# Shared-port scheduling cost, later bias table, norm epsilon step off POOL, and a reworked output epilogue with the final gain pre-scaled

A Trainium2 kernel in Tile, reviewed for correctness before it was run.

## The reference

~~~python
import jax, jax.numpy as jnp
from jax import lax
import numpy as np
D_MODEL = 1024
BATCH = 1
SEQ = 512
DEPTH = 1
CHUNK = 64
Q_BLOCK = 128
EPS = 1e-6
MLA_HEADS = 8
MLA_NOPE = 64
MLA_ROPE = 32
MLA_V = 64
MLA_Q_RANK = 384
MLA_KV_RANK = 256
ROPE_BASE = 10000.0
MLA_WIDTH = MLA_HEADS * MLA_V
DSA_HEADS = 8
DSA_HEAD_DIM = 64
DSA_WIDTH = DSA_HEADS * DSA_HEAD_DIM
IDX_HEADS = 8
IDX_DIM = 32
TOPK_MAX = 256
REL_BUCKETS = 32
REL_MAX_DIST = 128
IN_SPLITS = (MLA_Q_RANK, MLA_KV_RANK, MLA_ROPE, MLA_WIDTH,
             DSA_WIDTH, DSA_WIDTH, DSA_WIDTH, DSA_WIDTH,
             IDX_HEADS * IDX_DIM, IDX_DIM, IDX_HEADS,
             D_MODEL, D_MODEL)
IN_TOTAL = sum(IN_SPLITS)
kernel_name = 'hybrid_mla_dsa_gated_parallel'
def rmsnorm(x, g):
    xf = x.astype(jnp.float32)
    y = xf * lax.rsqrt(jnp.mean(xf * xf, axis=-1, keepdims=True) + EPS)
    return (y * g.astype(jnp.float32)).astype(x.dtype)
def rope(x, pos):
    half = x.shape[-1] // 2
    freqs = ROPE_BASE ** (-jnp.arange(half, dtype=jnp.float32) / half)
    ang = pos.astype(jnp.float32)[:, None] * freqs[None, :]
    cos = jnp.cos(ang)[None, :, None, :].astype(x.dtype)
    sin = jnp.sin(ang)[None, :, None, :].astype(x.dtype)
    x1, x2 = x[..., :half], x[..., half:]
    return jnp.concatenate([x1 * cos - x2 * sin, x1 * sin + x2 * cos], axis=-1)
def t5_bucket(rel):
    nb = REL_BUCKETS // 2
    max_exact = nb // 2
    ret = (rel > 0).astype(jnp.int32) * nb
    n = jnp.abs(rel)
    nf = jnp.maximum(n, 1).astype(jnp.float32)
    large = max_exact + (jnp.log(nf / max_exact) / np.log(REL_MAX_DIST / max_exact)
                         * (nb - max_exact)).astype(jnp.int32)
    large = jnp.minimum(large, nb - 1)
    return ret + jnp.where(n < max_exact, n, large)
def to_blocks(a):
    return jnp.moveaxis(a.reshape((a.shape[0], -1, Q_BLOCK) + a.shape[2:]), 1, 0)
def from_blocks(a):
    a = jnp.moveaxis(a, 0, 1)
    return a.reshape((a.shape[0], -1) + a.shape[3:])
def mla_attention(q_nope, q_pe, k_nope, k_pe, v, pos):
    scale = (MLA_NOPE + MLA_ROPE) ** -0.5
    key_chunk = pos // CHUNK
    def block(args):
        qn, qp, qpos = args
        logits = (jnp.einsum('bqhd,bkhd->bhqk', qn, k_nope)
                  + jnp.einsum('bqhr,bkr->bhqk', qp, k_pe))
        logits = logits.astype(jnp.float32) * scale
        mask = key_chunk[None, :] <= (qpos // CHUNK)[:, None]
        logits = jnp.where(mask[None, None], logits, -jnp.inf)
        p = jax.nn.softmax(logits, axis=-1).astype(v.dtype)
        return jnp.einsum('bhqk,bkhd->bqhd', p, v)
    out = lax.map(block, (to_blocks(q_nope), to_blocks(q_pe), pos.reshape(-1, Q_BLOCK)))
    return from_blocks(out)
def dsa_attention(q, k, v, q_idx, k_idx, w_idx, rel_bias, pos, topk):
    scale = DSA_HEAD_DIM ** -0.5
    key_chunk = pos // CHUNK
    gather = jax.vmap(lambda src, ids: src[ids])
    def block(args):
        qb, qi, wi, qpos = args
        qchunk = qpos // CHUNK
        s = jnp.einsum('bqhd,bkd->bqhk', qi, k_idx).astype(jnp.float32) * (IDX_DIM ** -0.5)
        score = jnp.einsum('bqhk,bqh->bqk', jax.nn.relu(s),
                           wi.astype(jnp.float32) * (IDX_HEADS ** -0.5))
        admissible = key_chunk[None, :] <= qchunk[:, None]
        score = jnp.where(admissible[None], score, -jnp.inf)
        _, idx = lax.top_k(score, topk)
        valid = (idx // CHUNK) <= qchunk[None, :, None]
        k_sel = gather(k, idx)
        v_sel = gather(v, idx)
        logits = jnp.einsum('bqhd,bqkhd->bhqk', qb, k_sel).astype(jnp.float32) * scale
        bias = rel_bias[t5_bucket(idx - qpos[None, :, None])]
        logits = logits + jnp.transpose(bias, (0, 3, 1, 2)).astype(jnp.float32)
        logits = jnp.where(valid[:, None], logits, -jnp.inf)
        p = jax.nn.softmax(logits, axis=-1).astype(v.dtype)
        return jnp.einsum('bhqk,bqkhd->bqhd', p, v_sel)
    out = lax.map(block, (to_blocks(q), to_blocks(q_idx), to_blocks(w_idx),
                          pos.reshape(-1, Q_BLOCK)))
    return from_blocks(out)
def setup_inputs(seed: int = 0) -> dict:
    key = jax.random.key(seed)
    ks = jax.random.split(key, 13)
    def dense(k, shape):
        return jax.random.normal(k, shape, jnp.float32) * shape[-2] ** -0.5
    def gain(k, shape):
        return 1.0 + 0.05 * jax.random.normal(k, shape, jnp.float32)
    return {
        'x': jax.random.normal(ks[0], (BATCH, SEQ, D_MODEL), jnp.float32),
        'norm_g': gain(ks[1], (DEPTH, D_MODEL)),
        'w_in': dense(ks[2], (DEPTH, D_MODEL, IN_TOTAL)),
        'g_q_lat': gain(ks[3], (DEPTH, MLA_Q_RANK)),
        'w_uq': dense(ks[4], (DEPTH, MLA_Q_RANK, MLA_HEADS * (MLA_NOPE + MLA_ROPE))),
        'g_kv_lat': gain(ks[5], (DEPTH, MLA_KV_RANK)),
        'w_ukv': dense(ks[6], (DEPTH, MLA_KV_RANK, MLA_HEADS * (MLA_NOPE + MLA_V))),
        'w_o_a': dense(ks[7], (DEPTH, MLA_WIDTH, D_MODEL)),
        'w_o_b': dense(ks[8], (DEPTH, DSA_WIDTH, D_MODEL)),
        'w_out': dense(ks[9], (DEPTH, D_MODEL, D_MODEL)),
        'rel_bias': 0.5 * jax.random.normal(ks[10], (REL_BUCKETS, DSA_HEADS), jnp.float32),
        'final_g': gain(ks[11], (D_MODEL,)),
    }
def reference(x, norm_g, w_in, g_q_lat, w_uq, g_kv_lat, w_ukv, w_o_a, w_o_b, w_out,
              rel_bias, final_g):
    B, S, _ = x.shape
    pos = jnp.arange(S, dtype=jnp.int32)
    topk = min(TOPK_MAX, S // 4)
    cuts = np.cumsum(IN_SPLITS)[:-1].tolist()
    for l in range(DEPTH):
        h = rmsnorm(x, norm_g[l])
        (q_lat, c_kv, k_rope, z_a, q_b, k_b, v_b, z_b,
         q_idx, k_idx, w_idx, gate_a, gate_b) = jnp.split(h @ w_in[l], cuts, axis=-1)
        q = (rmsnorm(q_lat, g_q_lat[l]) @ w_uq[l]).reshape(B, S, MLA_HEADS, MLA_NOPE + MLA_ROPE)
        q_nope, q_pe = q[..., :MLA_NOPE], rope(q[..., MLA_NOPE:], pos)
        kv = (rmsnorm(c_kv, g_kv_lat[l]) @ w_ukv[l]).reshape(B, S, MLA_HEADS, MLA_NOPE + MLA_V)
        k_nope, v_a = kv[..., :MLA_NOPE], kv[..., MLA_NOPE:]
        k_pe = rope(k_rope[:, :, None, :], pos)[:, :, 0, :]
        y_a = mla_attention(q_nope, q_pe, k_nope, k_pe, v_a, pos).reshape(B, S, MLA_WIDTH)
        y_a = y_a * jax.nn.silu(z_a)
        y_b = dsa_attention(q_b.reshape(B, S, DSA_HEADS, DSA_HEAD_DIM),
                            k_b.reshape(B, S, DSA_HEADS, DSA_HEAD_DIM),
                            v_b.reshape(B, S, DSA_HEADS, DSA_HEAD_DIM),
                            q_idx.reshape(B, S, IDX_HEADS, IDX_DIM), k_idx, w_idx,
                            rel_bias, pos, topk).reshape(B, S, DSA_WIDTH)
        y_b = y_b * jax.nn.silu(z_b)
        merged = (jax.nn.sigmoid(gate_a) * (y_a @ w_o_a[l])
                  + jax.nn.sigmoid(gate_b) * (y_b @ w_o_b[l]))
        x = x + merged @ w_out[l]
    return rmsnorm(x, final_g)
_drawn_inputs = setup_inputs
def setup_inputs(seed=0):
    import zlib
    import numpy as np
    out = dict(_drawn_inputs(seed))
    spreads = {}
    factors = {'norm_g': 4.559, 'g_q_lat': 8.0, 'g_kv_lat': 8.0, 'rel_bias': 3.131}
    for name, (base, spread) in spreads.items():
        noise = np.random.default_rng([zlib.crc32(name.encode()), seed]).standard_normal(out[name].shape)
        drawn = base * np.exp(spread * noise) if base else spread * noise
        out[name] = __import__('jax').numpy.asarray(drawn.astype(out[name].dtype))
    for name, factor in factors.items():
        out[name] = (out[name] * factor).astype(out[name].dtype)
    return out
~~~

## The kernel before

This version passed the check below.

Parts that the change does not touch are left out, as marked.

~~~python
import math
import random
from contextlib import ExitStack
import numpy as np
import concourse.bass as bass
import concourse.tile as tile
from concourse import mybir
from concourse._compat import with_exitstack
F32 = mybir.dt.float32
F32R = mybir.dt.float32r
BF16 = mybir.dt.bfloat16
AF = mybir.ActivationFunctionType
ALU = mybir.AluOpType
AX = mybir.AxisListType
ET = mybir.EngineType
P = 128
S = 512
D = 1024
NK = D // P
NT = S // P
QR, KVR, RD, NOPE, VD, HD = 384, 256, 32, 64, 64, 64
NH = 8
MW = NH * VD
CHUNK = 64
TOPK = 128
EPS = 1e-6
OFF_Q, OFF_KV, OFF_KR, OFF_ZA, OFF_QB, OFF_KB, OFF_VB, OFF_ZB = 0, 384, 640, 672, 1184, 1696, 2208, 2720
OFF_QI, OFF_KI, OFF_WI, OFF_GA, OFF_GB = 3232, 3488, 3520, 3528, 4552
NREL = 640
MASK = -1e30
FILL = -3.0e38
MARK = -3.4e38
NSLOT = 73
NRAW = 4
# ... lines 35 to 53 left out
class View:
    def __init__(self, buf, ap):
        self.buf, self.ap = buf, ap
    def __getitem__(self, idx):
        return View(self.buf, self.ap[idx])
    @property
    def f(self):
        return View(self.buf, self.ap.bitcast(F32))
    def re(self, pattern, **kw):
        return View(self.buf, self.ap.rearrange(pattern, **kw))
    @property
    def n(self):
# ... lines 66 to 68 left out
        return n
class Step:
    abias = 0.0
    late = 0.0
    moves = 0.0
    pair = False
# ... lines 75 to 83 left out
class Pool_:
    def __init__(self, bufs, fresh=None):
        self.free = list(bufs)
        self.used = {}
        self.fresh = fresh
    def give(self, req):
        if not self.free or (req.cap is not None and self.used.get(req.cls, 0) >= req.cap):
            return None
        self.free.sort(key=lambda b: max(b.w, b.r))
        self.used[req.cls] = self.used.get(req.cls, 0) + 1
        b = self.free.pop(0)
        b.cls = req.cls
        b.home = self
        if self.fresh:
            b.tile, b.written = self.fresh(b, req.cls), False
        return b
def put(*bufs):
    for b in bufs:
        b.home.used[b.cls] -= 1
        b.home.free.append(b)
class Thread:
    def __init__(self, gen, prio):
        self.gen, self.prio, self.req, self.alive, self.off = gen, prio, None, True, 0.0
class Flow:
    @staticmethod
    def lat(src, dst):
        if src == dst or src == "SP" or src is None:
            return 0.0
        if dst == "PE":
            return 0.26
        return {"PE": 0.2, "ACT": 0.15, "DVE": 0.16, "POOL": 0.08}[src]
    def __init__(self):
        self.free = {"PE": 0.6, "ACT": 0.73, "DVE": 0.93, "POOL": 0.73, "SP": 0.73}
        self.hw, self.dma = 0.73, 0.0
        self.pbias = PEARLY
        self.port = 0.0
        self.threads = []
    def spawn(self, gen, prio):
        t = Thread(gen, prio)
        self.threads.append(t)
        self.advance(t, None)
        return t
    def advance(self, t, value):
        t.off = JITTER * DRAWN.random()
        try:
            t.req = t.gen.send(value)
        except StopIteration:
            t.alive = False
            self.threads.remove(t)
    def start(self, step, eng):
        s = 0.0
        for b in step.ins:
            if not b.written and b not in step.outs:
                return math.inf
            s = max(s, b.w + (RAW_LAG.get(eng, 0.0) if b.by == eng else self.lat(b.by, eng)))
            if b.bank and eng != "PE":
                for e, r in b.reads.items():
                    if e != eng:
                        s = max(s, r + self.lat(e, eng))
        for b in step.outs:
            if not eng == b.by == "SP":
                s = max(s, b.w + self.lat(b.by, eng))
            for e, r in b.reads.items():
                s = max(s, r + self.lat(e, eng))
        self.due = max(self.free[eng], s + SETTLE.get(eng, 0.0))
        s = max(s, self.free[eng])
        return max(s, self.port) if self.shares(step, eng) else s
    @staticmethod
    def shares(step, eng):
        return step.pair if eng == "DVE" else eng == "POOL" and bool(step.ins) and not step.moves
    def run(self, stop=None):
        while self.threads:
            if stop and stop():
                return
            moved = False
            for t in sorted(self.threads, key=lambda t: t.prio):
                if isinstance(t.req, Get):
                    b = t.req.pool.give(t.req)
                    if b is not None:
                        self.advance(t, b)
                        moved = True
                elif isinstance(t.req, Until) and t.req.cond():
                    self.advance(t, None)
                    moved = True
            if moved:
                continue
            best = None
            for t in self.threads:
                if isinstance(t.req, Step):
                    for i, (eng, dur, emit) in enumerate(t.req.options):
                        s = self.start(t.req, eng)
                        key = (max(s, self.due) + BIAS * t.prio + t.off + YIELD * self.shares(t.req, eng) * (eng == "POOL"), t.prio)
                        if len(t.req.options) > 1:
                            fin = s + dur + {"POOL": self.pbias if t.req.pbias is None else t.req.pbias, "ACT": t.req.abias}.get(eng, 0.0)
                            cand = (fin, s, eng, dur, emit, key)
                        else:
                            cand = (0.0, s, eng, dur, emit, key)
                        if i == 0 or cand[0] < mine[0]:
                            mine = cand
                    if best is None or mine[5] < best[1][5]:
                        best = (t, mine)
            if best is None or best[1][1] == math.inf:
                raise RuntimeError("stuck: " + "; ".join(f"{t.gen.__name__}@{t.gen.gi_frame.f_lineno} {type(t.req).__name__} {getattr(t.req, 'cls', '')}" for t in self.threads))
            t, (_, s, eng, dur, emit, _) = best
            emit()
            step = t.req
            if eng == "SP":
                self.free["SP"] = s + 0.05
                self.hw = max(self.hw, s) + (0.65 if step.ins and step.outs else 0.475)
                self.dma = max(self.dma, self.hw + 0.65) + dur
                end = self.dma + (2.2 if step.ins and step.outs else 1.25 if s < 3.0 else 1.0) + step.late
            else:
                self.free[eng] = end = s + dur
                if self.shares(step, eng):
                    self.port = end
                if step.moves:
                    self.dma = max(self.dma, end + (1.0 if eng == "POOL" else 0.8)) + step.moves
                    end = self.dma + (1.25 if s < 3.0 else 1.0)
            for b in step.ins:
                b.r = b.reads[eng] = max(b.r, end)
                if isinstance(b, Part):
                    b.whole.r = b.whole.reads[eng] = max(b.whole.r, end)
            for b in step.outs:
                b.w = max(b.w, end)
                b.written, b.by = True, eng
                if isinstance(b, Part):
                    b.whole.w, b.whole.written, b.whole.by = max(b.whole.w, end), True, eng
            self.advance(t, None)
RAW_LAG = {"DVE": 0.125, "POOL": 0.1, "ACT": 0.1}
PEARLY = -0.5
BIAS = 0.004
SETTLE = {}
YIELD = 0.15
JITTER = 0
SEED = 1
DRAWN = random.Random(SEED)
TC_ARGS = {}
@with_exitstack
def tile_block(ctx: ExitStack, tc: tile.TileContext, a: dict, out: bass.AP, bias_dram: bass.AP):
    nc = tc.nc
    const = ctx.enter_context(tc.tile_pool(name="const", bufs=1))
    psum = ctx.enter_context(tc.tile_pool(name="psum", bufs=1, space=bass.MemoryType.PSUM))
    flow = Flow()
    run, spawn = flow.run, flow.spawn
    ctx.enter_context(tc.manual_schedule(engines={ET.PE, ET.DVE, ET.Activation, ET.Pool, ET.SP}))
    def fixed(name, shape, dt=F32):
        return Buf(const.tile(shape, dt, name=name), name)
    slots = ctx.enter_context(tc.tile_pool(name="slots", bufs=1, reuse_waits="tile"))
    rounded = {"w", "wo", "xg", "h", "qs", "th", "lat", "op", "qpe", "ph", "last", "vv", "ys", "mg", "oh", "hs"}
    uid = [0]
    def fresh(b, cls):
        uid[0] += 1
        return slots.tile([P, S], F32R if cls in rounded else F32, tag=b.name, name=f"{b.name}_{cls}{uid[0]}", bufs=1)
    SB = Pool_([Buf(None, f"s{i}") for i in range(NSLOT)], fresh)
    RAW = Pool_([fixed(f"raw{i}", [P, 1024]) for i in range(NRAW)])
    VV = Pool_([fixed(f"vv{i}", [P, 4, NT, P], F32R) for i in range(2)])
    QHI = Pool_([fixed(f"qhi{i}", [P, S], F32R) for i in range(4)])
    SMALL = Pool_([fixed(f"sm{i}", [P, 8]) for i in range(16)])
    PS = Pool_([Buf(psum.tile([P, 512], F32, name=f"ps{i}"), f"ps{i}") for i in range(8)])
    ps_bufs = set(id(b) for b in PS.free)
    for b in PS.free:
        b.bank = True
    def in_ps(v):
        return id(v.buf) in ps_bufs
# ... lines 248 to 251 left out
    def sc(x):
        return x.ap if isinstance(x, View) else x
    def bufs(*vs):
        return [v.buf for v in vs if isinstance(v, View)]
    def act_opt(dst, src, func=AF.Copy, scale=None, bias=None, accum=None):
        t = (0.05 if in_ps(src) else 0.1) + 0.00083 * src.n + ((0.18 if in_ps(src) else 0.09) if accum is not None else 0) + (0.09 if isinstance(scale, View) else 0)
        def emit():
            if func == AF.Copy and scale is None:
                nc.scalar.copy(dst.ap, src.ap)
            else:
                kw = {}
                if scale is not None:
                    kw["scale"] = sc(scale)
                if bias is not None:
                    kw["bias"] = sc(bias)
                if accum is not None:
                    kw["accum_out"] = sc(accum)
                nc.scalar.activation(dst.ap, src.ap, func, **kw)
        return ("ACT", t, emit)
    def act(dst, src, func=AF.Copy, scale=None, bias=None, accum=None):
        step = Step([act_opt(dst, src, func, scale, bias, accum)], bufs(dst, accum), bufs(src, scale, bias))
        step.count = 2 if accum is not None else 1
        return step
    def rounded_by_dve(dst, src):
        step = Step([("DVE", 0.1 + 0.00052 * src.n, lambda: nc.vector.tensor_copy(dst.ap, src.ap))], bufs(dst), bufs(src))
        step.pair = True
        return step
    def soon(step):
        step.pbias = 0.0
        return step
    def tt(dst, x, y, op, engs=("DVE",)):
        opts = []
        for e in engs:
            if e == "DVE":
                opts.append(("DVE", 0.07 + 0.00104 * x.n, lambda: nc.vector.tensor_tensor(dst.ap, x.ap, y.ap, op=op)))
            else:
                opts.append(("POOL", 0.15 + 0.0021 * x.n, lambda: nc.gpsimd.tensor_tensor(dst.ap, x.ap, y.ap, op=op)))
        step = Step(opts, bufs(dst), bufs(x, y))
        step.pair = not (in_ps(x) or in_ps(y))
        return step
    BOTH = ("DVE", "POOL")
    def stt(dst, x, s, y, op0, op1):
        step = Step([("DVE", (0.13 if isinstance(s, View) else 0.07) + 0.00104 * x.n,
                      lambda: nc.vector.scalar_tensor_tensor(dst.ap, x.ap, sc(s), y.ap, op0=op0, op1=op1))],
                    bufs(dst), bufs(x, s, y))
        step.pair = not (in_ps(x) or in_ps(y))
        return step
    def ts(dst, x, s1, s2, op0, op1=None):
        t = 0.1 + (0.00104 if in_ps(x) else 0.00052) * x.n
        kw = {} if op1 is None else {"op1": op1}
        step = Step([("DVE", t, lambda: nc.vector.tensor_scalar(dst.ap, x.ap, sc(s1), s2, op0, **kw))],
                    bufs(dst), bufs(x, s1))
        step.pair = not in_ps(x) and x.n > 8
        return step
    def scale_by(dst, x, s, engs=BOTH):
        opts = []
        for e in engs:
            if e == "DVE":
                t = 0.1 + (0.00104 if in_ps(x) else 0.00052) * x.n
                opts.append((e, t, lambda: nc.vector.tensor_scalar(dst.ap, x.ap, s.ap, None, ALU.mult)))
            elif e == "POOL":
                opts.append((e, 0.25 + 0.00083 * x.n,
                             lambda: nc.gpsimd.tensor_scalar(dst.ap, x.ap, s.ap, 1.0, ALU.mult, ALU.mult)))
            else:
                opts.append(act_opt(dst, x, AF.Copy, s))
        step = Step(opts, bufs(dst), bufs(x, s))
        step.pair = not in_ps(x)
        return step
    def small_pow(dst, src, mul):
        yield Step([("POOL", 0.17, lambda: nc.gpsimd.tensor_scalar(dst.ap, src.ap, mul, EPS, ALU.mult, ALU.add))],
                   bufs(dst), bufs(src))
        yield power(dst)
    def power(dst):
        w = dst.n
        return Step([("POOL", 0.3 + 0.17 * w,
                      lambda: nc.gpsimd.tensor_tensor(dst.ap, dst.ap, neghalf.tile[:, :w], op=ALU.pow))],
                    bufs(dst), bufs(dst))
    def lo_part(lo, x, hi, engs=BOTH):
        return tt(lo, x, hi.f, ALU.subtract, ("DVE",) if in_ps(x) else engs)
    def split_scaled(hi, lo, x, c):
        yield act(hi, x, AF.Copy, scale=c)
        yield stt(lo, x, c, hi.f, ALU.mult, ALU.subtract)
    def pe(time, outs, ins, emit, count=1):
        step = Step([("PE", time, emit)], bufs(*outs), bufs(*ins))
        step.count = count
        return step
    def stream(n):
        return max(0.0148 + n / 2400, 0.109) - 0.0015 * (n == 256)
    def mm(ps, pairs, start, stop, more=False):
        def emit():
# ... lines 342 to 347 left out
    def cut(pair, sl):
        return pair[0][:, sl], pair[1][:, sl]
    def turn(parts):
        def emit():
            for d, s in parts:
                nc.tensor.transpose(d.ap, s.ap, ident.tile)
        return pe(0.109 * len(parts), [d for d, _ in parts], [s for _, s in parts] + [ident.all], emit, len(parts))
    def dma(dst, src):
        d, s = (v.ap if isinstance(v, View) else v for v in (dst, src))
        n = 4
        for x in (dst.ap if isinstance(dst, View) else src.ap).shape:
            n *= x
        return Step([("SP", n / 360000.0, lambda: nc.sync.dma_start(d, s))], bufs(dst), bufs(src))
    def pool_dma(dst, src):
        s = src.ap if isinstance(src, View) else src
        step = Step([("POOL", 1.03, lambda: nc.gpsimd.dma_start(dst.ap, s))], bufs(dst), bufs(src))
        step.moves = 4.0 * dst.n * dst.ap.shape[0] / 360000
        yield step
    def act_dma(dst, src):
        step = Step([("ACT", 0.06, lambda: nc.scalar.dma_start(dst.ap, src))], bufs(dst), [])
        step.moves = 4.0 * dst.n * dst.ap.shape[0] / 360000
        return step
    def act_dma_out(dst, src):
        step = Step([("ACT", 0.06, lambda: nc.scalar.dma_start(dst, src.ap))], [], bufs(src))
        step.moves = 4.0 * src.n * src.ap.shape[0] / 360000
        return step
    def backward(v):
        a = v.ap
        (row, col) = a.ap
        return View(v.buf, bass.AP(a.tensor, a.offset + (col[1] - 1) * col[0], [row, [-col[0], col[1]]]))
    def pool_dma_out(dst, src):
        step = Step([("POOL", 1.03, lambda: nc.gpsimd.dma_start(dst, src.ap))], [], bufs(src))
        step.moves = 4.0 * src.n * src.ap.shape[0] / 360000
        yield step
    def memset(eng, v, value):
        n = {"DVE": 0.01, "POOL": 0.03}[eng] + 0.0005 * v.n
        e = nc.vector if eng == "DVE" else nc.gpsimd
        return Step([(eng, n, lambda: e.memset(v.ap, value))], bufs(v), [])
    ident = fixed("ident", [P, P])
    normg = fixed("normg", [P, NK])
    glat = fixed("glat", [P, 5])
    ropec = fixed("ropec", [P, S])
    ropes = fixed("ropes", [P, S])
    neghalf = fixed("neghalf", [P, 8])
    widx = fixed("widx", [P, NT, 8])
    kpe = [fixed(f"kpe{c}", [68, S], F32R) for c in "hl"]
    mask = [fixed(f"mask{i}", [P, P * (i + 1)]) for i in range(NT)]
    junk = fixed("junk", [P, S])
    warm = fixed("warm", [P, 8])
    zero = fixed("zero", [P, P // 2])
# ... lines 398 to 401 left out
    TOK = [slice(t * P, (t + 1) * P) for t in range(NT)]
    LO, HI = slice(0, 256), slice(256, 512)
    SCORED = slice(P, S)
    SWAP = [(k + 16) % 32 for k in range(32)]
    done = set()
    def is_done(*keys):
        return Until(lambda: all(k in done for k in keys))
    def setup():
        rq = yield slot("er")
        yield act_dma(rq.all.f[:, :256], a["w_qi"][0][:, :256])
        eraw["q", 0] = rq.all.f[:, :256], True
        yield memset("DVE", zero.all, 0.0)
        yield memset("DVE", neghalf.all, -0.5)
        yield act(warm.all, neghalf.all, AF.Exp)
    def warm_up():
        ps = yield bank("pv")
        z = zero.tile.bitcast(BF16)
        for _ in range(NWARM):
            yield pe(0.43, [ps.all], [zero.all], lambda: nc.tensor.matmul(
                ps.tile.rearrange("p (a b) -> p a b", b=P), z, z.rearrange("p (a b) -> p a b", a=1).to_broadcast([P, NT, P]), start=True, stop=True))
        put(ps)
    def setup_pool():
        yield memset("POOL", mask[0].all, 0.0)
        yield memset("POOL", mask[0][0:64, 64:128], MASK)
        yield Until(lambda: 3 in xt)
        yield from pool_dma(ident.all, a["ident"])
# ... lines 428 to 439 left out
        put(raw, rounded_)
        done.add("rope")
    FIRST = -1
    xt, eraw, xg, ewq, ewkv, eql, hT = {}, {}, {}, {}, {}, {}, {}
    def loads():
        for kp in range(4):
            for kk in range(2):
# ... lines 447 to 504 left out
    rbc = []
    def split_w(raw, w, dst, key, cls="w", cap=None, release=False, early=False):
        hi = yield slot(cls, cap)
        lo = yield slot(cls, cap)
# ... lines 509 to 660 left out
    def take_kx(raw, users):
        kx = yield bank("pv")
        for t in range(1, NT):
            yield ts(widx[:, t, :], raw[t].all.f[:, 320:328], NH ** -0.5, None, ALU.mult)
        yield turn([(kx[:64, TOK[t]], raw[t].all.f[:, 256:320]) for t in range(NT)])
        users[0] -= 1
        if not users[0]:
            put(*raw)
        k = yield slot("qs")
# ... lines 670 to 679 left out
        put(kr)
        done.add("kpe")
    score_users = [NT - 1]
    def scores(i):
        n = P * (i + 1)
        work = mask[i]
        for h in range(NH):
            yield Until(lambda: h in qs and ks)
            ps = yield bank("lg")
            yield pe(0.005 + n / 2400, [ps.all], [qs[h].all, ks[0].all], lambda: nc.tensor.matmul(
                ps.tile[:, :n], qs[h].tile[:96, TOK[i]], ks[0].tile[:96, :n], start=True, stop=True))
            yield act(ps[:, :n], ps[:, :n], AF.Relu, scale=RD ** -0.5)
            w = widx[:, i, h : h + 1]
            if h == 0:
                yield ts(work.all, ps[:, :n], w, 0.0, ALU.mult, ALU.add)
            else:
                yield stt(work.all, ps[:, :n], w, work.all, ALU.mult, ALU.add)
            put(ps)
        yield memset("POOL", work[0:64, n - 64 : n], FILL)
        score_users[0] -= 1
        if score_users[0] == 0:
            put(*qs.values(), *ks)
        flow.spawn(topk(i), PTOPK)
    def topk(i):
        n = P * (i + 1)
        work = mask[i]
        for r in range(TOPK // 8):
            m8 = yield Get(SMALL)
            t = 0.07 + 0.00104 * n
            yield Step([("DVE", t, lambda: nc.vector.max(m8.tile, work.tile))], [m8], [work])
            yield Step([("DVE", t + 0.068, lambda: nc.vector.match_replace(work.tile, m8.tile, work.tile, MARK))], [work], [m8])
            put(m8)
        yield ts(work.all, work.all, MARK, MASK, ALU.not_equal, ALU.mult)
        done.add(("mask", i))
        if i == NT - 1:
            flow.pbias = LATE
    def bias_table():
        yield is_done("loads")
        yield from pool_dma(rb.all, a["rel_bias"])
        yield act(rbs.all, rb.all)
        yield tt(rbs[32:64, :], rb[32:64, :], rbs[32:64, :].f, ALU.subtract)
        oh = []
        for c in range(2):
            raw = yield slot("raw")
            yield from pool_dma(raw.all[:64, :320], a["onehot"][:, 320 * c : 320 * c + 320])
            oh.append((yield slot("oh")))
            yield act(oh[c].all[:64, :320], raw.all[:64, :320])
            put(raw)
        toep = yield slot("tmp", TCAP)
        toep2 = yield slot("tmp", TCAP)
        for tp, o, c0, c1 in ((toep, oh[0], 0, 320), (toep2, oh[1], 320, 640)):
            ps = yield bank("pv")
            yield pe(0.14, [ps.all], [rbs.all, o.all], lambda: nc.tensor.matmul(
                ps.tile[:NH, :320], rbs.tile, o.tile[:64, :320], start=True, stop=True))
            yield act(tp.all.f[:NH, : c1 - c0], backward(ps[:NH, : c1 - c0]))
            put(ps)
            yield from pool_dma_out(bass.AP(bias_dram.tensor, NREL - c1, [[NREL, NH], [1, c1 - c0]]), tp.all.f[:NH, : c1 - c0])
        put(*oh, toep, toep2)
        done.add("bias")
    jobs = []
    sums_due = [SUMS_AT]
    class Job:
        def __init__(self, src, widths, body, cls="w", cap=None, prep=None):
            self.src, self.widths, self.body, self.raw, self.parts, self.cls, self.cap = src, widths, body, None, {}, cls, cap or WCAP
            self.prep = prep
            jobs.append(self)
    def fetcher():
        yield is_done("loads")
        for job in jobs:
            raw = yield Get(RAW)
# ... lines 750 to 754 left out
    def splitter():
        for job in jobs:
            yield Until(lambda: job.raw is not None)
            if job.prep:
                if job.body:
                    yield from job.prep(job)
                else:
                    spawn(job.prep(job), 9)
                continue
            for p, w in enumerate(job.widths):
                o = sum(job.widths[:p])
# ... lines 766 to 770 left out
    def whole(pair):
        return pair[0].all, pair[1].all
    def proj(name, c, take, prio):
        def body(job):
            yield Until(lambda: 0 in job.parts and 0 in hT)
# ... lines 776 to 814 left out
    def proj2(first, second):
# ... lines 816 to 866 left out
        Job(a[second[0]][second[1]], [512, 512], body, prep=prep)
    def seven(times, part, c11, c21, c12, c22, end):
        sums = set()
        def take(key, step, release=None):
            yield step
            if release:
# ... lines 873 to 907 left out
    def values2():
# ... lines 909 to 957 left out
        def body(job):
            out = []
            for _ in range(4):
                out.append((yield slot("pair")))
            def end():
                for half in range(2):
                    spawn(take(half, out[2 * half : 2 * half + 2]), 8)
# ... lines 965 to 1085 left out
    SC_A = (NOPE + RD) ** -0.5
# ... lines 1087 to 1161 left out
    LAST = Pool_([])
    LOCK = Pool_([Buf(None, "lock")])
# ... lines 1164 to 1173 left out
    ya, yb = {}, {}
    def attend(br, h, probs, ready, prio):
        y = (ya if br == "a" else yb)
        j, b = divmod(h, 2)
# ... lines 1178 to 1220 left out
        done.add((br, h))
    def normalise(probs, total, summed, ready, engs, bias):
        yield Until(lambda: len(summed) == NT)
        yield Step([("DVE", 0.08, lambda: nc.vector.reciprocal(total.tile[:, 4:8], total.tile[:, 0:4]))], [total], [total])
# ... lines 1225 to 1364 left out
    left1, left2, left3, left4, base = {}, {}, {}, {}, {}
    def split_m(x, n, dst, key):
        hi = yield slot("mg")
        lo = yield slot("mg")
# ... lines 1369 to 1422 left out
    def w_pair(first, second):
        x, y = first, second
        return bass.AP(x.tensor, x.offset, [x.ap[0], [y.offset - x.offset, 2], x.ap[1]])
    def split_b(raw, key, last):
        hi = yield slot("wo", 32)
        lo = yield slot("wo", 32)
        yield act(hi.all, raw)
        yield soon(lo_part(lo.all, raw, hi.all))
        if last:
            put(raw.buf)
        right[key] = (hi, lo)
    def out_job(product, c):
        h, g = {1: (0, 0), 2: (0, 1), 3: (1, 1), 4: (0, 1), 6: (0, 0)}.get(product, (0, 0))
        def prep(job):
# ... lines 1437 to 1440 left out
            elif product in (5, 7):
                t = yield slot("wsum")
                yield soon(tt(t.all.f, raw[1], raw[0], ALU.subtract, BOTH))
                put(job.raw)
                yield from split_b(t.all.f, (product, c), product == 5)
                if product == 7:
                    sums[c] = t
            else:
                for i in range(2):
                    yield Until(lambda: 2 * c + i in sums)
                    t = sums[2 * c + i].all.f
                    yield soon(tt(t, raw[i], t, ALU.add if product == 6 else ALU.subtract, BOTH))
                    if i == 1:
                        put(job.raw)
# ... lines 1455 to 1458 left out
            src = w_pair(w_block(1, 0, c), w_block(1, 1, c))
        else:
            src = a["w_out"][4 * h + 2 * g + c]
        Job(src, [512, 512], None, prep=prep)
    xr, fg = {}, {}
    def final_loads():
        yield Until(lambda: 0 in left3)
        for t in range(NT):
            for half in range(2):
                x = yield slot("xr")
                yield dma(x.all.f, a["x"][TOK[t], half * 512 : (half + 1) * 512])
                xr[t, half] = x
        for half in range(2):
            f = yield slot("fg")
            yield dma(f.all.f, a["final_g"][half * 512 : (half + 1) * 512].partition_broadcast(P))
            fg[half] = f
        done.add("final")
    ssf = [fixed(f"ssf{t}", [P, 4]) for t in range(NT)]
    rg = {}
    def finish(t, half, c0, c1, ps, nth, last, keep=False):
        r = xr[t, half].all.f[:, c0:c1]
        yield stt(r, ps[:, c0:c1], 0.5, r, ALU.mult, ALU.add)
        if not keep:
            put(ps)
        done.add(("read", t, nth))
        if last:
            yield Until(lambda: t in begun)
            rs = begun[t]
            step = Step([("DVE", 0.16 + 0.00104 * r.n, lambda: nc.vector.tensor_tensor_reduce(
                junk.tile[:, : r.n], r.ap, r.ap, op0=ALU.mult, op1=ALU.add, scale=1.0, scalar=rs.tile[:, 1:2],
                accum_out=rs.tile[:, 0:1]))], [junk, rs], bufs(r) + [rs])
            step.count = 2
            yield step
            done.add(("sum", t))
        else:
            spawn(square(t, r, nth), 0)
        if half == 0 and t != 1:
            return
        if (t, half) not in rg:
            rg[t, half] = yield slot("rg")
        yield stt(rg[t, half].all.f[:, c0:c1], r, D ** 0.5, fg[half].all.f[:, c0:c1], ALU.mult, ALU.mult)
        done.add(("g", t, nth))
    def square(t, r, nth):
        yield act(junk[:, : r.n], r, AF.Square, accum=ssf[t][:, nth : nth + 1])
        done.add(("sq", t, nth))
    begun = {}
    def scale_out(t, count):
        rs = yield Get(SMALL)
        yield Until(lambda: ("sq", t, 0) in done and ("sq", t, 1) in done)
        more = int(count == 3)
        yield ts(rs[:, more : more + 1], ssf[t][:, 0:1], ssf[t][:, 1:2], D * EPS, ALU.add, ALU.add)
        if more and t == 1:
            begun[t] = rs
            yield is_done(("sum", t))
        elif more:
            yield is_done(("sq", t, 2))
            yield tt(rs[:, 0:1], rs[:, 1:2], ssf[t][:, 2:3], ALU.add)
        yield power(rs[:, 0:1])
        if t != 1:
            x = xr[t, 0].all.f
            yield ts(rs[:, 2:3], rs[:, 0:1], D ** 0.5, None, ALU.mult)
            yield stt(x, x, rs[:, 2:3], fg[0].all.f, ALU.mult, ALU.mult)
            yield dma(out[TOK[t], 0:512], x)
        yield Until(lambda: all(("g", t, i) in done for i in range(int(t != 1), count)))
        for half, engs in ((0, ("DVE",)), (1, ("ACT",))):
            if half == 0 and t != 1:
                continue
            x = rg[t, half].all.f
            yield scale_by(x, x, rs[:, 0:1], engs)
            dst = out[TOK[t], half * 512 : (half + 1) * 512]
            yield act_dma_out(dst, x) if half and t == 1 else dma(dst, x)
    def product(n, banks, left, cols, more=False):
        for k in range(4):
            yield Until(lambda: k in left and (n, k) in right)
            for i in range(2):
                x = cut(left[k], slice(cols + i * P, cols + i * P + P))
                yield mm3(banks[i].all, x, whole(right[n, k]), k == 0 and not more, k == 3, more)
            put(*right[n, k])
    def z_parts(z, i):
        return [(z[1], 0, 256), (z[2], 256, 512)] if i else [(z[0], 0, 512)]
    def output():
        x, w, y, z, v = [], [], [], [], []
# ... lines 1541 to 1543 left out
        def keep_half(ps, dst, i, release):
            s = yield slot("part")
            yield act(s.all.f, ps.all, AF.Copy, scale=0.5)
            if release:
                put(ps)
# ... lines 1549 to 1557 left out
        for i in range(2):
            spawn(keep_half(w[i], seven, i, True), 0)
        for k in range(4):
            put(*left1[k])
        yield Until(lambda: len(one) == 2)
        yield from product(2, x, left2, 0, True)
        yield is_done("final")
        for i in range(2):
            spawn(finish(i, 0, 0, 512, x[i], 0, False), 0)
        yield from get_banks(y)
        yield from product(6, y, left3, 0)
        def partial(i):
            u2, u3 = one[i].all.f, seven[i].all.f
            yield stt(u2, y[i].all, 0.5, u2, ALU.mult, ALU.add)
            put(y[i])
            yield soon(tt(u3, u3, u2, ALU.add, BOTH))
            for t, half, u in ((2 + i, 1, u3), (2 + i, 0, u3), (i, 1, u2)):
                r = xr[t, half].all.f
                yield soon(tt(r, r, u, ALU.add, BOTH))
                done.add(("sum", t, half))
            put(one[i], seven[i])
        for i in range(2):
# ... lines 1580 to 1582 left out
        for k in range(4):
            yield Until(lambda: k in left3 and (5, k) in right)
            for i in range(2):
                x = cut(left3[k], slice(256 + i * P, 256 + i * P + P))
                for ps, c0, c1 in z_parts(z, i):
                    yield mm3(ps[:, c0:c1], x, cut(right[5, k], slice(c0, c1)), k == 0, k == 3)
            put(*right[5, k])
# ... lines 1590 to 1612 left out
    for item in QUEUE.split():
# ... lines 1614 to 1627 left out
        elif kind == "sb":
            dsa_jobs(int(n), how)
        elif kind == "ou":
            out_job(*outs.pop(0))
    for m in range(2 * NK):
        branch_out("ab"[m // NK], m % NK)
        for _ in range(OUT_AT.count(m)):
            out_job(*outs.pop(0))
    for o in outs:
        out_job(*o)
    spawn(setup(), 0)
    spawn(loads(), 0)
    spawn(warm_up(), 0)
    spawn(setup_pool(), PSET)
# ... lines 1642 to 1666 left out
PSQ = 2.0
PSET = 0.0
NORM = ('DVE', 'POOL', 'ACT')
NORM_ABIAS = -0.4
NORM_B = ('DVE', 'ACT')
NORM_BIAS = 0
NWARM = 9
XAT = 3
QPOOL = 1
PHCAP = 4
WCAP = 8
TCAP = 5
PTOPK = 18.0
PSCORE = 13.0
PFILL = 14.0
PHEAD = 6.0
OUT_AT = (0, 2, 4, 8, 10, 11, 13)
ORDER = [0,1,2,3]
QUEUE = 'ga0 ga1 pe ma0 va0 ga2 za0 ma1 va1 ga3 za1 ma2 ga4 za2 ma3 ga5 za3 sb0 zb0 ga6 ga7 sb1 VB GB0 GB1 sb2 zb1 GB2 GB3 sb3 zb2 GB4 GB5 ou zb3 gb6 ou gb7 ou'
LATE = 1.5
PSUMS = 4.0
PCAP = 9
NHELD = 4
SUMS_AT = ('a', 6)
AWAY = (0, 1, 2, 3, 4, 5, 6, 7)
def _shape_constants():
    half = RD // 2
    freqs = (np.float32(10000.0) ** (-np.arange(half, dtype=np.float32) / np.float32(half))).astype(np.float32)
    ang = np.arange(S, dtype=np.float32)[:, None] * freqs[None, :]
    cos, sin = np.cos(ang).T.astype(np.float32), np.sin(ang).T.astype(np.float32)
    ropec = np.tile(np.concatenate([cos, cos], 0), (4, 1))
    ropes = np.tile(np.concatenate([-sin, sin], 0), (4, 1))
    rel = np.arange(-511, NREL - 511)
    n = np.abs(rel)
    nf = np.maximum(n, 1).astype(np.float32)
    large = 8 + (np.log(nf / np.float32(8)) / np.float32(np.log(16)) * np.float32(8)).astype(np.int32)
    bucket = (rel > 0) * 16 + np.where(n < 8, n, np.minimum(large, 15))
    onehot = (np.arange(32)[:, None] == bucket[None, :]).astype(np.float32)
# ... lines 1705 to 1746 left out
def kernel(**inputs):
# ... lines 1748 to 1751 left out
    aps = {k: nc.dram_tensor(k, v.shape, F32, kind="ExternalInput").ap() for k, v in arrays.items()}
    out = nc.dram_tensor("out", (S, D), F32, kind="ExternalOutput").ap()
    bias_dram = nc.dram_tensor("bias_scratch", (NH, P, NREL), F32, kind="Internal").ap()
# ... lines 1755 to 1759 left out
~~~

## The change

The change refines the build-time list scheduler: alternating between DVE and POOL on their shared port now carries a cost, and POOL-issued DMAs get new time estimates. It moves the small multiply-add before the inverse square root in `small_pow` from POOL to ACT or DVE, and it starts the bias table only after the first MLA head. In the epilogue, `final_g` is multiplied once by `D ** 0.5`. Every finished piece is multiplied by its gain into an `rg` buffer ahead of time, so only one per-row scaling remains before each output DMA.

~~~diff
--- before.py
+++ after.py
@@ -115,9 +115,9 @@
     def __init__(self):
         self.free = {"PE": 0.6, "ACT": 0.73, "DVE": 0.93, "POOL": 0.73, "SP": 0.73}
         self.hw, self.dma = 0.73, 0.0
         self.pbias = PEARLY
-        self.port = 0.0
+        self.port, self.holder = 0.0, None
         self.threads = []
     def spawn(self, gen, prio):
         t = Thread(gen, prio)
         self.threads.append(t)
@@ -171,9 +171,10 @@
             for t in self.threads:
                 if isinstance(t.req, Step):
                     for i, (eng, dur, emit) in enumerate(t.req.options):
                         s = self.start(t.req, eng)
-                        key = (max(s, self.due) + BIAS * t.prio + t.off + YIELD * self.shares(t.req, eng) * (eng == "POOL"), t.prio)
+                        change = SWITCH * (self.shares(t.req, eng) and eng != self.holder and s < self.port + 0.01)
+                        key = (max(s, self.due) + change + BIAS * t.prio + t.off + YIELD * self.shares(t.req, eng) * (eng == "POOL"), t.prio)
                         if len(t.req.options) > 1:
                             fin = s + dur + {"POOL": self.pbias if t.req.pbias is None else t.req.pbias, "ACT": t.req.abias}.get(eng, 0.0)
                             cand = (fin, s, eng, dur, emit, key)
                         else:
@@ -194,12 +195,12 @@
                 end = self.dma + (2.2 if step.ins and step.outs else 1.25 if s < 3.0 else 1.0) + step.late
             else:
                 self.free[eng] = end = s + dur
                 if self.shares(step, eng):
-                    self.port = end
+                    self.port, self.holder = end, eng
                 if step.moves:
                     self.dma = max(self.dma, end + (1.0 if eng == "POOL" else 0.8)) + step.moves
-                    end = self.dma + (1.25 if s < 3.0 else 1.0)
+                    end = self.dma + (1.25 if s < 3.0 else 1.0) + step.late
             for b in step.ins:
                 b.r = b.reads[eng] = max(b.r, end)
                 if isinstance(b, Part):
                     b.whole.r = b.whole.reads[eng] = max(b.whole.r, end)
@@ -213,8 +214,9 @@
 PEARLY = -0.5
 BIAS = 0.004
 SETTLE = {}
 YIELD = 0.15
+SWITCH = 0.1
 JITTER = 0
 SEED = 1
 DRAWN = random.Random(SEED)
 TC_ARGS = {}
@@ -317,9 +319,10 @@
         step = Step(opts, bufs(dst), bufs(x, s))
         step.pair = not in_ps(x)
         return step
     def small_pow(dst, src, mul):
-        yield Step([("POOL", 0.17, lambda: nc.gpsimd.tensor_scalar(dst.ap, src.ap, mul, EPS, ALU.mult, ALU.add))],
+        yield Step([("ACT", 0.1, lambda: nc.scalar.activation(dst.ap, src.ap, AF.Copy, scale=mul, bias=EPS)),
+                    ("DVE", 0.1, lambda: nc.vector.tensor_scalar(dst.ap, src.ap, mul, EPS, ALU.mult, ALU.add))],
                    bufs(dst), bufs(src))
         yield power(dst)
     def power(dst):
         w = dst.n
@@ -359,9 +362,10 @@
             n *= x
         return Step([("SP", n / 360000.0, lambda: nc.sync.dma_start(d, s))], bufs(dst), bufs(src))
     def pool_dma(dst, src):
         s = src.ap if isinstance(src, View) else src
-        step = Step([("POOL", 1.03, lambda: nc.gpsimd.dma_start(dst.ap, s))], bufs(dst), bufs(src))
+        step = Step([("POOL", 0.53, lambda: nc.gpsimd.dma_start(dst.ap, s))], bufs(dst), bufs(src))
+        step.late = 0.0 if isinstance(src, View) else 2.5
         step.moves = 4.0 * dst.n * dst.ap.shape[0] / 360000
         yield step
     def act_dma(dst, src):
         step = Step([("ACT", 0.06, lambda: nc.scalar.dma_start(dst.ap, src))], bufs(dst), [])
@@ -375,9 +379,9 @@
         a = v.ap
         (row, col) = a.ap
         return View(v.buf, bass.AP(a.tensor, a.offset + (col[1] - 1) * col[0], [row, [-col[0], col[1]]]))
     def pool_dma_out(dst, src):
-        step = Step([("POOL", 1.03, lambda: nc.gpsimd.dma_start(dst, src.ap))], [], bufs(src))
+        step = Step([("POOL", 0.53, lambda: nc.gpsimd.dma_start(dst, src.ap))], [], bufs(src))
         step.moves = 4.0 * src.n * src.ap.shape[0] / 360000
         yield step
     def memset(eng, v, value):
         n = {"DVE": 0.01, "POOL": 0.03}[eng] + 0.0005 * v.n
@@ -713,9 +717,9 @@
         done.add(("mask", i))
         if i == NT - 1:
             flow.pbias = LATE
     def bias_table():
-        yield is_done("loads")
+        yield is_done("loads", BIAS_AT)
         yield from pool_dma(rb.all, a["rel_bias"])
         yield act(rbs.all, rb.all)
         yield tt(rbs[32:64, :], rb[32:64, :], rbs[32:64, :].f, ALU.subtract)
         oh = []
@@ -1470,34 +1474,35 @@
                 xr[t, half] = x
         for half in range(2):
             f = yield slot("fg")
             yield dma(f.all.f, a["final_g"][half * 512 : (half + 1) * 512].partition_broadcast(P))
+            yield act(f.all.f, f.all.f, AF.Copy, scale=D ** 0.5)
             fg[half] = f
         done.add("final")
     ssf = [fixed(f"ssf{t}", [P, 4]) for t in range(NT)]
     rg = {}
     def finish(t, half, c0, c1, ps, nth, last, keep=False):
         r = xr[t, half].all.f[:, c0:c1]
+        if (t, half) not in rg:
+            rg[t, half] = yield slot("rg")
+        y = rg[t, half].all.f[:, c0:c1]
         yield stt(r, ps[:, c0:c1], 0.5, r, ALU.mult, ALU.add)
         if not keep:
             put(ps)
         done.add(("read", t, nth))
         if last:
             yield Until(lambda: t in begun)
             rs = begun[t]
             step = Step([("DVE", 0.16 + 0.00104 * r.n, lambda: nc.vector.tensor_tensor_reduce(
-                junk.tile[:, : r.n], r.ap, r.ap, op0=ALU.mult, op1=ALU.add, scale=1.0, scalar=rs.tile[:, 1:2],
-                accum_out=rs.tile[:, 0:1]))], [junk, rs], bufs(r) + [rs])
+                y.ap, r.ap, r.ap, op0=ALU.mult, op1=ALU.add, scale=1.0, scalar=rs.tile[:, 1:2],
+                accum_out=rs.tile[:, 0:1]))], bufs(y) + [rs], bufs(r) + [rs])
             step.count = 2
+            step.pair = True
             yield step
             done.add(("sum", t))
         else:
             spawn(square(t, r, nth), 0)
-        if half == 0 and t != 1:
-            return
-        if (t, half) not in rg:
-            rg[t, half] = yield slot("rg")
-        yield stt(rg[t, half].all.f[:, c0:c1], r, D ** 0.5, fg[half].all.f[:, c0:c1], ALU.mult, ALU.mult)
+        yield soon(tt(y, r, fg[half].all.f[:, c0:c1], ALU.mult, ("DVE",) if last or t == 1 and half else BOTH))
         done.add(("g", t, nth))
     def square(t, r, nth):
         yield act(junk[:, : r.n], r, AF.Square, accum=ssf[t][:, nth : nth + 1])
         done.add(("sq", t, nth))
@@ -1513,17 +1518,10 @@
         elif more:
             yield is_done(("sq", t, 2))
             yield tt(rs[:, 0:1], rs[:, 1:2], ssf[t][:, 2:3], ALU.add)
         yield power(rs[:, 0:1])
-        if t != 1:
-            x = xr[t, 0].all.f
-            yield ts(rs[:, 2:3], rs[:, 0:1], D ** 0.5, None, ALU.mult)
-            yield stt(x, x, rs[:, 2:3], fg[0].all.f, ALU.mult, ALU.mult)
-            yield dma(out[TOK[t], 0:512], x)
-        yield Until(lambda: all(("g", t, i) in done for i in range(int(t != 1), count)))
-        for half, engs in ((0, ("DVE",)), (1, ("ACT",))):
-            if half == 0 and t != 1:
-                continue
+        yield Until(lambda: all(("g", t, i) in done for i in range(count)))
+        for half, engs in ((0, ("DVE",) if t == 1 else ("ACT",) if t == 0 else ("ACT", "DVE")), (1, ("ACT",))):
             x = rg[t, half].all.f
             yield scale_by(x, x, rs[:, 0:1], engs)
             dst = out[TOK[t], half * 512 : (half + 1) * 512]
             yield act_dma_out(dst, x) if half and t == 1 else dma(dst, x)
@@ -1685,8 +1683,9 @@
 QUEUE = 'ga0 ga1 pe ma0 va0 ga2 za0 ma1 va1 ga3 za1 ma2 ga4 za2 ma3 ga5 za3 sb0 zb0 ga6 ga7 sb1 VB GB0 GB1 sb2 zb1 GB2 GB3 sb3 zb2 GB4 GB5 ou zb3 gb6 ou gb7 ou'
 LATE = 1.5
 PSUMS = 4.0
 PCAP = 9
+BIAS_AT = ('a', 0)
 NHELD = 4
 SUMS_AT = ('a', 6)
 AWAY = (0, 1, 2, 3, 4, 5, 6, 7)
 def _shape_constants():
~~~

## The check

The check is the build for the chip, then a run in the instruction-level simulator with its race detector on. The run must end, and the outputs must be finite and agree with the reference within bounds. The ways it can end:

A. it passes
B. a data race: two accesses to the same memory (SBUF, PSUM or DRAM) that nothing orders, a PSUM bank conflict among them
C. a semaphore race: a wait that different increments can meet, or an increment or clear that is not ordered with a wait and can change what the wait sees
D. deadlock or hang: instructions wait on each other for ever, whether the build finds the cycle, the simulator stops, or the run times out
E. NaN or inf turns up in an output or on the way
F. wrong values: finite, but they differ from the reference by more than the check allows
G. a read of memory that was never written or still holds another tile's data, or an access out of bounds
H. the build refuses the kernel: no space, an operand or instruction that the hardware rules do not allow, or a check of the builder such as low-precision accumulation
I. the chip stops the program with an error

## The review, before the run

**Scheduler cost.** `change = SWITCH * (...)` only alters the key that picks the next step. `start` still requires `b.written` for inputs that are not also outputs of the step, and Tile still derives the semaphores from the emitted order. `step.late` has a class default of 0.0, so `act_dma` and `pool_dma_out` steps are safe.

**`small_pow`.** ACT computes `scale=mul, bias=EPS` under Copy with immediates. The Trainium skill's "ScalarE: Activation LUTs" gives exactly func(scale·in+bias). The DVE option uses the old arithmetic. `power(dst)` on POOL depends on `dst`. A small build risk remains if the builder dislikes a float bias on Copy.

**`bias_table`.** It now waits for `("loads", ('a', 0))`. `attend` adds `(br, h)` to `done`, and MLA does not use the T5 bias, so no cycle is visible. It takes two `raw`, two `oh` and two `tmp` slots later than before. Slot starvation is possible but unlikely with 73 slots.

**`fg` scaling.** The DMA is followed by an in-place ACT copy with scale 32, and only then is `fg[half]` assigned. Readers come after `is_done("final")`. r·(32·g)·rs equals the old product, so numerics hold.

**`scale_out`.** It now waits for `("g", t, i)` for every i in `range(count)`. Every `finish` now adds its `g`, because the early return is gone. The counts match.

**`tensor_tensor_reduce` output.** It writes `y` as scratch, then `tt` overwrites `y` on DVE. This is write-after-write on tracked bytes, so it is safe. The POOL option of `tt` has only SBUF operands.

**`rg` allocation: the place that deserves the least trust.** `finish` now begins with
`if (t, half) not in rg: rg[t, half] = yield slot("rg")`, followed by `y = rg[t, half].all.f[:, c0:c1]`.
This is a test, a suspension, then a store. `spawn` calls `advance(t, None)`, which runs a new thread only to its first yield, and that is now this request. The slot is handed out later, in `run`.

Two threads on the same `(t, half)` do exist. `z_parts(z, 1)` returns `[(z[1], 0, 256), (z[2], 256, 512)]`, so one half-row of output is finished in two column pieces. `scale_out` confirms it with `count == 3`, including a branch for `t != 1` that adds `ssf[t][:, 2:3]`.

Product 5 completes both z pieces in the same k loop. It appears to feed block (3, 1) with `keep=True`, before another product accumulates onto the same banks. The spawning lines are not shown, but a loop over `z_parts` would spawn both `finish` threads with no scheduler pass between them.

In that case:
1. Thread 1 tests, finds no key and requests a slot.
2. Thread 2 tests, finds no key and requests a slot.
3. In one pass of `run`, thread 1 gets slot A and binds `y` to A[:, 0:256].
4. Thread 2 gets slot B, replaces `rg[3, 1]` and binds `y` to B[:, 256:512].
5. Both add their `g`, and `scale_out` reads `rg[3, 1].all.f`, which is B over 512 columns.

Columns 0:256 of B were never written as this tile. The slot was very probably used before, so those bytes belong to an earlier tile. `Buf.written` covers the whole buffer, so the scheduler cannot see it.

The old code requested the slot only after the `stt` step. The first thread obtained its slot before the second thread's `stt` was picked, so the second found the key. The final (1, 1) pieces are probably spawned apart, since the split lets the first half finish while the second still multiplies.

If the hidden loop yields between the two spawns, the hazard may close and the rest looks sound.

**Capacity.** `rg` grows from 5 to 8 slots late in the kernel, when weight slots are being returned, so it should fit.

A 33%, B 2%, C 1%, D 5%, E 5%, F 3%, G 48%, H 3%, I 0%

Forecast: G.

## The result

The version read memory that it had not written, or went out of bounds.

~~~text
RuntimeError: Attempt to read data for sbuf tensor s16_rg763_4675 (id: 818) accessed memory that's potentially conflicting with
  - s16_wsum619_3929 (line 238, id: 674)
~~~

## The repair

A later version passed the same check. Against the failing version:

~~~diff
--- before.py
+++ after.py
@@ -1477,19 +1477,21 @@
             yield dma(f.all.f, a["final_g"][half * 512 : (half + 1) * 512].partition_broadcast(P))
             yield act(f.all.f, f.all.f, AF.Copy, scale=D ** 0.5)
             fg[half] = f
         done.add("final")
     ssf = [fixed(f"ssf{t}", [P, 4]) for t in range(NT)]
     rg = {}
     def finish(t, half, c0, c1, ps, nth, last, keep=False):
         r = xr[t, half].all.f[:, c0:c1]
         if (t, half) not in rg:
+            rg[t, half] = None
             rg[t, half] = yield slot("rg")
+        yield Until(lambda: rg[t, half] is not None)
         y = rg[t, half].all.f[:, c0:c1]
         yield stt(r, ps[:, c0:c1], 0.5, r, ALU.mult, ALU.add)
         if not keep:
             put(ps)
         done.add(("read", t, nth))
         if last:
             yield Until(lambda: t in begun)
             rs = begun[t]
             step = Step([("DVE", 0.16 + 0.00104 * r.n, lambda: nc.vector.tensor_tensor_reduce(
~~~

## Why

**Fault.** The changed `finish` begins with a test, a suspension and a store on one shared key:

`if (t, half) not in rg:`
`rg[t, half] = yield slot("rg")`
`y = rg[t, half].all.f[:, c0:c1]`

`spawn` runs a new thread only to its first yield, which for `finish` is now this slot request whenever the key is missing. The slot itself is handed out later, in `run`. A second `finish` for the same `(t, half)` that starts in between still finds no key and requests a slot of its own.

Such pairs exist: `z_parts(z, 1)` returns `[(z[1], 0, 256), (z[2], 256, 512)]`, two column pieces of one half-row.

The order of events is:

1. Both threads test the key and both request a slot.
2. The first is given a slot, stores it under the key and binds `y` to its own columns of that slot.
3. The second is given another slot, overwrites `rg[t, half]` and binds `y` to its columns of the second slot.
4. Each thread multiplies into its own 256 columns and adds its `("g", t, nth)`, so the wait in `scale_out` is met.
5. `scale_out` takes `x = rg[t, half].all.f`, the second slot at its full 512 columns, and `scale_by(x, x, rs[:, 0:1], engs)` reads all of them. Only 256 were written.

The message fits. `fresh` names tiles `{slot}_{class}{uid}`, so `s16_rg763` is slot s16 handed out for class `rg`, and `s16_wsum619` is an earlier holder of s16. In the code shown, a `wsum` tile is written at full width (`tt(t.all.f, ...)` in `out_job`), so half of the bytes read would still belong to it. In the code shown, `scale_by` is the first reader of an `rg` tile; `finish` only writes it.

The build-time scheduler could not notice. `b.written` is one flag for the whole buffer, and the 256-column write sets it.

The old `finish` had the same test-and-store, but after `yield stt(...)`. `run` emits one step per pass and serves pending requests before the next step. The test followed directly on an emitted step (the `stt`, or the reduce when `last` is set). With a slot free, the thread that reached the test first therefore stored its key before the step leading to the other thread's test was emitted. Moving the request to the top of the generator removed that separation.

**Repair.** `rg[t, half] = None`, set before the yield, makes the test and the reservation one uninterrupted act, so a second thread no longer requests a slot. `yield Until(lambda: rg[t, half] is not None)` then holds that thread until the slot is stored. Both are needed: with the placeholder alone, the second thread could evaluate `None.all`. Both pieces now land in one tile, and the waits on every `g` cover all 512 columns before the read. This cures the fault; it does not merely silence the check.

The repair changes nothing else, and the later version passed. The port-switch cost, the POOL DMA estimates, `small_pow`, `BIAS_AT`, the pre-scaled `final_g` and the `tensor_tensor_reduce` into `y` are therefore not the cause.

**Not settled.** The lines that spawn the `z_parts` threads are left out. The message names neither the `(t, half)` nor the columns, so it stays open which half-row failed, which piece stored last, and whether more than one key was hit.

## On a chip

Yes, by the code: `scale_by` would scale 256 columns of leftover bytes (here `wsum` data) and the DMA would send them to `out`, so part of at least one half-row would be wrong with nothing in the code shown to report it. The correct products would sit unused in the other slot. This rests on the code alone; no chip run is shown.

## The review in hindsight

The review chose G and named the cause. The deciding step was reading `if (t, half) not in rg: rg[t, half] = yield slot("rg")` as "a test, a suspension, then a store" and checking that `spawn` stops a new thread at exactly that request. It then followed the consequence to the full-width read in `scale_out` and explained why the old placement after `stt` had been safe. The message, an `rg` tile over an older tile of the same slot, agrees.

At least two statements stayed guesses and are still unconfirmed: that the block is (3, 1), and that the (1, 1) pieces are spawned apart. The review marked them with "appears" and "probably", and the spawning lines are not shown.

## What to carry to other kernels

When a generator-based scheduler fills a shared table with "test, yield for the resource, store", ask whether two threads can carry the same key and whether both can pass the test before either stores. Moving such a request earlier, ahead of a step that used to separate the threads, can open the gap. Reserve the key before the yield and make later threads wait for the real value. A whole-buffer "written" flag does not protect a reader of the full tile when each writer fills only a column range.
